# A change to a kernel

A Trainium2 kernel in Tile for eight cores. Each change is traced through the code before it is run; then its result is given, and at the end why.

## The inputs

From the reference program:

~~~python
D_MODEL = 1024
BATCH = 1
SEQ = 512
DEPTH = 2
MLA_HEADS = 8
MLA_Q_LORA = 256
MLA_KV_LORA = 128
MLA_NOPE = 64
MLA_ROPE = 32
MLA_V = 64
MLA_WIDTH = MLA_HEADS * MLA_V
DIFF_HEADS = 4
DIFF_HEAD_DIM = 64
DIFF_WIDTH = DIFF_HEADS * 2 * DIFF_HEAD_DIM
DIFF_ROT = DIFF_HEAD_DIM // 4
ROPE_THETA = 500000.0
Q_BLOCK = 128
DEEPNORM_ALPHA = (2 * DEPTH) ** 0.25
DEEPNORM_BETA = (8 * DEPTH) ** -0.25
LN_EPS = 1e-5
RMS_EPS = 1e-6
IN_SPLITS = (MLA_Q_LORA, MLA_KV_LORA, MLA_ROPE, MLA_WIDTH,
             DIFF_WIDTH, DIFF_WIDTH, DIFF_WIDTH, DIFF_WIDTH, 2 * D_MODEL)
IN_COLS = sum(IN_SPLITS)
kernel_name = "hybrid_mla_diffattn_gated_deepnorm"
_drawn_inputs = setup_float32
def setup_float32(seed: int = 0) -> dict:
    key = jax.random.key(0)
    ks = jax.random.split(key, 16)
    f32 = jnp.float32
    def nrm(k, shape, scale):
        return jax.random.normal(k, shape, f32) * scale
    return {
        "x": jax.random.normal(ks[0], (BATCH, SEQ, D_MODEL), f32),
        "w_in": nrm(ks[1], (DEPTH, D_MODEL, IN_COLS), D_MODEL ** -0.5),
        "g_q": 1.0 + nrm(ks[2], (DEPTH, MLA_Q_LORA), 0.02),
        "w_q_up": nrm(ks[3], (DEPTH, MLA_Q_LORA, MLA_HEADS * (MLA_NOPE + MLA_ROPE)), MLA_Q_LORA ** -0.5),
        "g_kv": 1.0 + nrm(ks[4], (DEPTH, MLA_KV_LORA), 0.02),
        "w_kv_up": nrm(ks[5], (DEPTH, MLA_KV_LORA, MLA_HEADS * (MLA_NOPE + MLA_V)), MLA_KV_LORA ** -0.5),
        "diff_lambda": nrm(ks[6], (DEPTH, 4, DIFF_HEAD_DIM), 0.1),
        "g_diff": 1.0 + nrm(ks[7], (DEPTH, 2 * DIFF_HEAD_DIM), 0.02),
        "w_branch_a": nrm(ks[8], (DEPTH, MLA_WIDTH, D_MODEL), MLA_WIDTH ** -0.5),
        "w_branch_b": nrm(ks[9], (DEPTH, DIFF_WIDTH, D_MODEL), DIFF_WIDTH ** -0.5),
        "b_merge": nrm(ks[10], (DEPTH, 2 * D_MODEL), 0.02),
        "w_out": nrm(ks[11], (DEPTH, D_MODEL, D_MODEL), D_MODEL ** -0.5 * DEEPNORM_BETA),
        "ln_gamma": 1.0 + nrm(ks[12], (DEPTH, D_MODEL), 0.02),
        "ln_beta": nrm(ks[13], (DEPTH, D_MODEL), 0.02),
    }
def setup_float32(seed=0):
    import zlib
    import numpy as np
    out = dict(_drawn_inputs(seed))
    spreads = {}
    factors = {'g_q': 8.0,
     'w_q_up': 3.677,
     'g_kv': 8.0,
     'w_kv_up': 3.32,
     'diff_lambda': 3.052,
     'g_diff': 8.0,
     'w_branch_a': 3.306,
     'b_merge': 8.0}
    for name, (base, spread) in spreads.items():
        noise = np.random.default_rng([zlib.crc32(name.encode()), seed]).standard_normal(out[name].shape)
        drawn = base * np.exp(spread * noise) if base else spread * noise
        out[name] = __import__('jax').numpy.asarray(drawn.astype(out[name].dtype))
    for name, factor in factors.items():
        out[name] = (out[name] * factor).astype(out[name].dtype)
    return out
def setup_inputs():
    return {k: jnp.asarray(v).astype(jnp.bfloat16) for k, v in setup_float32(0).items()}
~~~

## The kernel

This version passes the check below. Parts that the changes do not touch are left out, as marked.

~~~python
import math
import numpy as np
from concourse import mybir
import concourse.bass as bass
from concourse.replica_groups import PhysicalAddress, get_dma_mask_from_physical, logical_to_physical_core_id
BF = mybir.dt.bfloat16
HF = mybir.dt.float16
F32 = mybir.dt.float32
AF = mybir.ActivationFunctionType
ALU = mybir.AluOpType
AX = mybir.AxisListType
ROPE_THETA = 500000.0
ALPHA = 4 ** 0.25
G8 = [list(range(8))]
def input_shard_spec():
    c8 = ("core_a", "core_b", "hbm")
    return {
        "w_q_up": (None, None, c8),
        "w_kv_up": (None, None, c8),
    }
def _angles(half):
    inv = ROPE_THETA ** (-np.arange(half, dtype=np.float32) / np.float32(half))
    return np.arange(512, dtype=np.float32)[:, None] * inv.astype(np.float32)[None, :]
# ... lines 24 to 49 left out
def place(ops, tiles, pools):
    LAT = {True: 0.08, False: 0.2}
# ... lines 52 to 57 left out
    def tail(n):
        if n not in rank:
            rank[n] = by[n][2] + by[n][8] + max([tail(m) + LAT[by[m][1] == by[n][1]] for m in succ[n]], default=0.0)
        return rank[n]
# ... lines 62 to 97 left out
def kernel(tc, ins, outs):
# ... lines 99 to 111 left out
    with tc.sbuf_pool(name="const", bufs=1) as cp, \
# ... lines 113 to 116 left out
            tc.tile_pool(name="ps_s", bufs=4, space=bass.MemoryType.PSUM) as ps_s, \
            tc.tile_pool(name="ps_t", bufs=2, space=bass.MemoryType.PSUM) as ps_t, \
            tc.tile_pool(name="ps_a", bufs=2, space=bass.MemoryType.PSUM) as ps_a:
        def pS():
            return ps_s.tile([128, 512], F32, name="pS", tag="s")
        def pA():
            return ps_a.tile([128, 512], F32, name="pA", tag="a")
        def pT(dt=HF):
            return ps_t.tile([128, 1024], dt, name="pT", tag="t")
# ... lines 126 to 128 left out
        def ld(out, in_):
            if hold[0]:
                held.append((out, in_))
                return
            i = nc.sync.dma_start(out=out, in_=in_)
            if gate[0] is not None:
                tc.add_manual_dep(i.ins, gate[0].ins.name, mybir.DependencyInfo(mybir.DependencyClass.Sync, mybir.DependencyReason.DATA), reason="load order")
        xall = cp.tile([128, 4, 1024], BF, name="xall")
        idb = cp.tile([128, 128], BF, name="idb")
        wc = wp.tile([128, 8, 512], BF, name="wc")
        nc.gpsimd.memset(wc[:, :, 416:512], 0.0)
        def load_c(l):
            for j in range(2):
                ld(out=wc[:, 4 * j:4 * j + 4, 0:416], in_=w_in[l, j * 512:(j + 1) * 512, 0:416].rearrange("(k p) c -> p k c", p=128))
        def load_mla(l):
            w = wp.tile([128, 2, 96], BF, name=f"wqraw{l}")
            ld(out=w[:], in_=ins["w_q_up"][l, :, :].rearrange("(k p) c -> p k c", p=128))
            wkv = wp.tile([128, 128], BF, name=f"wkv{l}")
            ld(out=wkv[:], in_=ins["w_kv_up"][l, :, :])
            return w, wkv
        wqs = [wp.tile([128, 2, 128], BF, name=f"wq{l}") for l in range(2)]
        def prep_mla(l, after=None):
            w, wq = mraw[l][0], wqs[l]
            m_ = [nc.gpsimd.tensor_copy(out=wq[:, :, 0:96], in_=w[:]),
                  nc.gpsimd.tensor_scalar_mul(out=wq[:, :, 96:112], in0=w[:, :, 80:96], scalar1=-1.0),
                  nc.gpsimd.tensor_copy(out=wq[:, :, 112:128], in_=w[:, :, 64:80])]
            if after is not None:
                for i in m_:
                    tc.add_manual_dep(i.ins, after.ins.name, mybir.DependencyInfo(mybir.DependencyClass.NoSync, mybir.DependencyReason.SCHED_ONLY), reason="order")
        bases = (928, 1440, 1952, 2464)
        def load_d(l, j):
            w = wp.tile([128, 8, 128], BF, name=f"wd{j}", tag=f"wd{j}")
            ld(out=w[:], in_=w_in[l, :, bass.ds(hd * 128 + bases[j], 128)].rearrange("(k p) c -> p k c", p=128))
            return w
        def load_ga(l):
            wga = wp.tile([128, 8, 64], BF, name="wga", tag="wga")
            ld(out=wga[:], in_=w_in[l, :, bass.ds(pid * 64 + 416, 64)].rearrange("(k p) c -> p k c", p=128))
            return wga
        def load_gates(l):
            wg = wp.tile([128, 8, 256], BF, name="wg", tag="wg")
            for j in range(2):
                ld(out=wg[:, 4 * j:4 * j + 4, :], in_=w_in[l, j * 512:(j + 1) * 512, bass.ds(pid * 256 + 2976, 256)].rearrange("(k p) c -> p k c", p=128))
            return wg
        def load_branches(l):
            wbb = wp.tile([128, 4, 1024], BF, name="wbb", tag="wbb")
            for j in range(2):
                ld(out=wbb[:, 2 * j:2 * j + 2, :], in_=ins["w_branch_b"][l, j * 256:(j + 1) * 256, :].rearrange("(h v) c -> v h c", v=128))
            wba = wp.tile([128, 4, 1024], BF, name="wba", tag="wba")
            for j in range(2):
                ld(out=wba[:, 2 * j:2 * j + 2, :], in_=ins["w_branch_a"][l, j * 256:(j + 1) * 256, :].rearrange("(h v) c -> v h c", v=128))
            return wba, wbb
        def load_out(l):
            wo = wp2.tile([128, 8, 1024], BF, name="wo", tag="wo")
            for j in range(4):
                ld(out=wo[:, 2 * j:2 * j + 2, :], in_=ins["w_out"][l, j * 256:(j + 1) * 256, :].rearrange("(k p) c -> p k c", p=128))
            return wo
        load_c(0)
        cs = cp.tile([128, 2, 512], HF, name="cs")
        nc.gpsimd.memset(cs[:, 0, :], 1.0)
        nc.gpsimd.memset(cs[:, 1, :], 0.0)
        ld(out=idb[:], in_=idb_d[:, :])
        xo = cp.tile([128, 512], BF, name="xo")
        ld(out=xo[:], in_=ins["x"][0, bass.ds(pid * 64, 64), :].rearrange("t (h c) -> (t h) c", h=2))
        krt = cp.tile([128, 64], F32, name="krt")
        gqk = cp.tile([128, 2, 256], BF, name="gqk")
        nc.gpsimd.memset(gqk[64:128, :, 128:256], 0.0)
        for t in range(4):
            ld(out=xall[:, t, :], in_=ins["x"][0, t * 128:(t + 1) * 128, :])
            if t == 1:
                ld(out=krt[64:128, :], in_=kr_d[bass.ds(pid * 64, 64), :])
            if t == 2:
                ld(out=gqk[0:64, :, :].rearrange("p l c -> p (l c)"), in_=ins["g_q"][:, :].rearrange("l c -> (l c)").partition_broadcast(64))
        ld(out=gqk[64:128, :, 0:128], in_=ins["g_kv"][:, :].rearrange("l c -> (l c)").partition_broadcast(64).rearrange("p (l c) -> p l c", l=2))
        hmat = cp.tile([128, 4, 128], HF, name="hmat")
        ld(out=hmat[:], in_=hm_d[:, :, :])
# ... lines 204 to 210 left out
        tm = cp.tile([128, 512], F32, name="tm")
        nc.gpsimd.memset(tm[0:64, :], 1.0 / math.sqrt(96.0))
        ld(out=tm[64:128, :], in_=tm_d[:, :])
        hold[0] = True
# ... lines 215 to 217 left out
        dl = cp.tile([128, 2, 4, 64], BF, name="dl")
        ld(out=dl[:], in_=ins["diff_lambda"][:, :, :].rearrange("l a d -> (l a d)").partition_broadcast(128))
        gdr = cp.tile([128, 2, 128], BF, name="gdr")
        ld(out=gdr[:], in_=ins["g_diff"][:, :].rearrange("l d -> (l d)").partition_broadcast(128))
        bmr = cp.tile([128, 2, 2], BF, name="bmr")
# ... lines 223 to 227 left out
        pmat = cp.tile([128, 2, 128], HF, name="pmat")
        ld(out=pmat[:], in_=pm_d[:, :, :])
        pair = cp.tile([128, 128], F32, name="pair")
        ld(out=pair[:], in_=pair_d[:, :])
        lng = cp.tile([128, 2, 2, 512], BF, name="lng")
        wo = load_out(0)
        hold[0] = False
        def release(after):
            gate[0] = after
            for o, i in held:
                ld(out=o, in_=i)
            gate[0] = None
        negh = cp.tile([128, 2], F32, name="negh")
        nc.gpsimd.memset(negh[:], -0.5)
        ybs = [cp.tile([128, 8, 64], HF, name=f"ybs{l}") for l in range(2)]
        for l in range(2):
            nc.gpsimd.memset(ybs[l][:], 0.0)
        yhl = [cp.tile([128, 2, 64], HF, name=f"yhl{t}") for t in range(4)]
        for t in range(4):
            nc.gpsimd.memset(yhl[t][:], 0.0)
        wz = cp.tile([128, 512], BF, name="wz")
        nc.vector.memset(wz[:], 0.0)
        og = [cp.tile([128, 8, 256], BF, name=f"og{b}") for b in range(2)]
        for b in range(2):
            nc.vector.memset(og[b][:], 0.0)
        def warm(T, n, w=512):
            for _ in range(n):
                nc.tensor.matmul(T[:, 0:w], lhsT=wz[:, 0:128], rhs=wz[:, 0:w], start=True, stop=True)
        order = tc.manual_schedule(engines={mybir.EngineType.PE, mybir.EngineType.DVE, mybir.EngineType.Activation})
        order.__enter__()
        pid_t = nc.tensor.partition_id()
        pid_v = nc.vector.partition_id()
        par_s = nc.scalar.partition_id() % 2
        par_v = pid_v % 2
        par_t = pid_t % 2
        C = pA()
        warm(C, 10, 256)
        nc.vector.memset(C[0:64, 256:257], 16e-3)
        xTo0 = cp.tile([128, 8, 64], BF, name="xTo0")
        tp_ = pT(BF)
        for j in range(4):
            nc.tensor.transpose(tp_[:, j * 128:(j + 1) * 128], xo[:, j * 128:(j + 1) * 128], idb[:])
        nc.vector.tensor_copy(out=xTo0[:].rearrange("p (k h) f -> p k h f", h=2), in_=tp_[:, 0:512].rearrange("p (k f h) -> p k h f", k=4, h=2))
        xT = cp.tile([128, 8, 512], BF, name="xT0", tag="xTbig")
        def x_tr(T, t):
            for k in range(8):
                nc.tensor.transpose(T[:, k * 128:(k + 1) * 128], xall[:, t, k * 128:(k + 1) * 128], idb[:])
        def x_ev(T, t):
            iv = T[:].rearrange("p (k f) -> p k f", k=8)
            (nc.scalar.copy if t == 3 else nc.vector.tensor_copy)(out=xT[:, :, t * 128:(t + 1) * 128], in_=iv)
        def xt_tile():
            return ps_s.tile([128, 1024], BF, name="xt", tag="s")
        warm(C, 3, 256)
        xt0 = xt_tile()
        x_tr(xt0, 0)
        x_ev(xt0, 0)
        warm(C, 1, 256)
        def c_mm(C, lhs, wc, KO, i0, n):
            i = i0
            for k in range(8):
                for h in range(2):
                    nc.tensor.matmul(C[h * 64:(h + 1) * 64, 0:256], lhsT=lhs(k), rhs=wc[:, KO[k], h * 256:(h + 1) * 256], start=i == 0, stop=i == n - 1)
                i += 1
        colls, blocks, arrive = {}, {}, []
        def enter(key, outs_, n):
            blocks[key] = tc.collective(replica_groups=G8, shared_outs=[o[:] for o in outs_], sems=n, stream=key)
            colls[key] = blocks[key].__enter__()
        def close(key):
            blocks[key].__exit__(None, None, None)
        def a2a(dst, src, i):
            cc = colls["y"]
            inc = cc.remote_dma_broadcast_einops(dst, src, remote_sem=cc.sems[i], rearrange="R P S F -> S P R F")
            arrive.append((i, inc, dst))
        KT = [(k % 2) * 4 + k // 2 for k in range(8)]
        KO = list(range(8))
        c_mm(C, lambda k: xTo0[:, k, :], wc, KT, 0, 8)
        bmh = cp.tile([128, 2, 2], F32, name="bmh")
        kvc = cp.tile([128, 129], F32, name="kvc")
        nc.vector.memset(kvc[64:128, 128:129], math.sqrt(128e-6))
        ob = [cp.tile([128, 129], F32, name=f"ob{u}") for u in range(2)]
        for u in range(2):
            nc.vector.memset(ob[u][:, 128:129], math.sqrt(128e-5))
        gds = cp.tile([128, 2, 128], F32, name="gds")
        lam_init = [0.8 - 0.6 * math.exp(-0.3 * i) for i in range(2)]
        lpr = cp.tile([128, 2, 2, 64], F32, name="lpr")
        dlv = dl[:].rearrange("p l (a b) d -> p l a b d", b=2)
        nlam = cp.tile([128, 2], F32, name="nlam")
        lsum = cp.tile([128, 4], F32, name="lsum")
        lexp = cp.tile([128, 4], F32, name="lexp")
        late, khi = {}, []
        vd_last = [None]
        def load_ln(l):
            for i, nm in enumerate(("ln_gamma", "ln_beta")):
                for h in range(2):
                    ld(out=lng[h * 64:(h + 1) * 64, l, i, :], in_=ins[nm][l, h * 512:(h + 1) * 512].partition_broadcast(64))
        def late_loads(after):
            gate[0] = after
            late["wba"], late["wbb"] = load_branches(1)
            late["wo"] = load_out(1)
            gate[0] = None
        for l in range(2):
            last = l == 1
            nv = 1 if last else 2
            junk = sp.tile([128, 384], BF, name="junk")
            junkd = sp.tile([128, 129], BF, name="junkd")
            wq_d, wk_d, wv_d, wgb = wd
            wkv = mraw[l][1]
            def X(k, a=0, n=512):
                return xT[:, k, a:a + n] if l == 0 else xT[k // 4][:, k % 4, a:a + n]
            def xq(k, a=0, n=256):
                return (xT[:, k, :] if l == 0 else xT[k // 4][:, k % 4, :])[:, bass.ds(par_t * 256 + a, n)]
            ops = []
            def op(name, eng, dur, deps, fn, rel=0.0, alloc=None, uses=(), lat=0.0):
                ops.append((name, eng, dur, tuple(deps), fn, rel, alloc, tuple(uses), lat))
            PS = {}
            PM = 0.263
            YP = 128
            GD = HF if last else F32
            R = dict(q=7.2, kdb=0.0, qd=4.0, vd=9.0, ga=9.8, gb=11.3, gm=13.0) if l == 0 else dict(q=0.0, kdb=1.5, qd=0.0, vd=2.0, ga=2.0, gb=2.0, gm=2.0)
            qk = sp.tile([128, 768], HF, name="qk")
            qkc = sp.tile([128, 768], HF, name="qkc")
            qks = sp.tile([128, 768], HF, name="qks")
            qkr = sp.tile([128, 768], HF, name="qkr")
            ds = [sp.tile([128, 2], F32, name=f"ds{u}") for u in range(2)]
            rs = [sp.tile([128, 1], F32, name=f"rs{t}") for t in range(4)]
            rr = [sp.tile([128, 1], F32, name=f"rr{t}") for t in range(4)]
            gts = [sp.tile([128, 8, 64], GD, name=f"gts{l}{j}") for j in range(2)]
            gtg = [sp.tile([128, 8, 64], GD, name=f"gtg{l}{j}") for j in range(2)]
            o2 = [sp.tile([128, 128], F32, name=f"o2{u}") for u in range(2)]
            dr = [sp.tile([128, 2], F32, name=f"dr{u}") for u in range(2)]
            obm = [sp.tile([128, 1], F32, name=f"obm{u}") for u in range(2)]
            obr = [sp.tile([128, 1], F32, name=f"obr{u}") for u in range(2)]
            yb = [sp.tile([128, 128], HF, name=f"yb{u}") for u in range(2)]
            gsab = sp.tile([128, 512], F32, name="gsab")
            th = sp.tile([128, 512], F32, name="th")
            VD = sp.tile([128, 4, 128], HF, name="VD")
            V = sp.tile([128, 2, 256], HF, name="V")
            kh = sp.tile([128, 512], HF, name="kh")
            qh = sp.tile([128, 512], HF, name="qh")
            kl = sp.tile([128, 512], HF, name="kl")
            qf = sp.tile([128, 512], F32, name="qf")
            ql = sp.tile([128, 512], HF, name="ql")
            yas = sp.tile([YP, 8, 64], HF, name=f"yas{l}")
            yag = cp.tile([YP, 8, 64], HF, name=f"yag{l}")
            ybg = cp.tile([128, 8, 64], HF, name="ybg", tag="ybg")
            cg = sp.tile([128, 2, 2, 2, 512], HF, name="cg")
            mm_ = nc.tensor.matmul
            qs = bass.ds(par_v * 256, 256)
            ms = [sp.tile([128, 1], F32, name="ms")]
            rstd = sp.tile([128, 1], F32, name="rstd")
            ra = sp.tile([128, 32], F32, name="ra")
            rb = sp.tile([128, 32], F32, name="rb")
            cl = sp.tile([128, 256], F32, name="cl")
            chl = sp.tile([128, 2, 256], HF, name="chl")
            csend = sp.tile([128, 4 * nv, 64], HF, name=f"csend{l}")
            op("csq", "A", 0.45, [], lambda: nc.scalar.activation(out=junk[0:64, 0:257], in_=C[0:64, 0:257], func=AF.Square, scale=1.0 / 16.0, accum_out=ms[0][0:64, :]))
            def f():
                nc.vector.tensor_copy(out=kvc[64:128, 0:128], in_=C[64:128, 0:128])
                nc.vector.scalar_tensor_tensor(out=junkd[64:128, :], in0=kvc[64:128, :], scalar=1.0 / 128.0, in1=kvc[64:128, :], op0=ALU.mult, op1=ALU.mult, accum_out=ms[0][64:128, :])
            op("ckq", "D", 0.4, [], f)
            pw = []
            op("crs", "G", 0.55, ["csq", "ckq"], lambda: pw.append(nc.gpsimd.tensor_tensor(out=rstd[:], in0=ms[0][:], in1=negh[:, 0:1], op=ALU.pow)))
            def f():
                nc.vector.tensor_mul(out=ra[64:128, :], in0=C[64:128, 128:160], in1=krt[64:128, 0:32])
                nc.vector.tensor_mul(out=rb[64:128, 0:16], in0=C[64:128, 144:160], in1=krt[64:128, 32:48])
                nc.vector.tensor_mul(out=rb[64:128, 16:32], in0=C[64:128, 128:144], in1=krt[64:128, 48:64])
                for c in (192, 224):
                    nc.vector.tensor_add(out=cl[64:128, c:c + 32], in0=ra[64:128, :], in1=rb[64:128, :])
            op("ckr", "D", 0.6, ["ckq"], f)
            def f():
                nc.vector.scalar_tensor_tensor(out=cl[:, 0:192], in0=C[:, 0:192], scalar=rstd[:], in1=gqk[:, l, 0:192], op0=ALU.mult, op1=ALU.mult)
                nc.vector.scalar_tensor_tensor(out=cl[0:64, 192:256], in0=C[0:64, 192:256], scalar=rstd[0:64, :], in1=gqk[0:64, l, 192:256], op0=ALU.mult, op1=ALU.mult)
                nc.vector.tensor_copy(out=chl[:, 0, :], in_=cl[:])
                if not last:
                    nc.vector.tensor_sub(out=chl[:, 1, :], in0=cl[:], in1=chl[:, 0, :])
            op("ccl", "D", 1.15, ["crs", "ckr"], f)
            def f():
                for s in range(nv):
                    for j in range(2):
                        o = (s * 2 + j) * 128
                        nc.tensor.transpose(PS["ct"][:, o:o + 128], chl[:, s, j * 128:(j + 1) * 128], idh)
            op("ctr", "P", 0.3, ["ccl"], f, alloc=("t", "ct"), uses=["ct"])
            def f():
                cs_i = nc.scalar.copy(out=csend[:], in_=PS["ct"][:, 0:256 * nv].rearrange("p (k f) -> p k f", k=4 * nv))
                cc = colls["c"]
                inc = cc.remote_dma_broadcast_einops(cg[:, 0:nv].rearrange("p s j g (r f) -> p (s j g) r f", r=8), csend[:], remote_sem=cc.sems[0], repeat="R p k f -> S p k R f")
                cc.wait_inc(cc.sems[0], inc, acquire=[cg[:, 0:nv]])
                close("c")
                enter("y", [yag, ybg] + gtg, 4)
                if l == 0:
                    release(cs_i)
                else:
                    gate[0] = cs_i
                    late["wg"] = load_gates(1)
                    gate[0] = None
            op("cg", "A", 0.5, ["ctr"], f, uses=["ct"], lat=2.4 if last else 3.9)
            def f():
                for k in range(4):
                    mm_(PS["KD"][:], lhsT=wk_d[:, KO[k], :], rhs=X(k), start=k == 0, stop=False)
            if l == 0:
                for t in range(1, 4):
                    op(f"xt{t}", "P", 0.5, [f"xt{t - 1}"] if t > 1 else [], lambda t=t: x_tr(PS[f"xt{t}"], t), rel=(0.0, 0.0, 0.5, 1.5)[t], alloc=("s", f"xt{t}", xt_tile), uses=[f"xt{t}"])
                    op(f"xc{t}", "A" if t == 3 else "D", 0.95 if t == 3 else 0.6, [f"xt{t}"], lambda t=t: x_ev(PS[f"xt{t}"], t), uses=[f"xt{t}"])
                op("kw", "P", 0.6, ["xt3"], lambda: warm(PS["KD"], 2), rel=2.0, alloc=("s", "KD"), uses=["KD"])
                op("kw4", "P", 0.3, ["kw", "ctr"], lambda: warm(PS["KD"], 1), uses=["KD"])
                op("kda", "P", 4 * PM, ["kw4", "xc1", "xc2", "xc3"], f, rel=3.4, uses=["KD"])
            else:
                op("kda", "P", 4 * PM, [], f, alloc=("s", "KD"), uses=["KD"])
            def f():
                for k in range(4, 8):
                    mm_(PS["KD"][:], lhsT=wk_d[:, KO[k], :], rhs=X(k), start=False, stop=k == 7)
            op("kdb", "P", 4 * PM, ["kda"], f, rel=R["kdb"], uses=["KD"])
            op("kde", "A", 0.5, ["kdb"], lambda: nc.scalar.copy(out=qk[:, 256:768], in_=PS["KD"][:]), uses=["KD"])
            for h in range(2):
                def f(h=h):
                    for k in range(4 * h, 4 * h + 4):
                        mm_(PS["QD"][:, 0:256], lhsT=wq_d[:, KO[k], :], rhs=xq(k), start=k == 0, stop=k == 7)
                op(("qda", "qd")[h], "P", 2.1 * PM, ["kda"] if h == 0 else ["qda", "kdb"], f, rel=R["qd"] if l == 0 or h == 0 else 1.5, alloc=("s", "QD") if h == 0 else None, uses=["QD"])
            op("qde", "D", 0.35, ["qd"], lambda: nc.vector.tensor_scalar_mul(out=qk[:, 0:256], in0=PS["QD"][:, 0:256], scalar1=0.125), uses=["QD"])
# ... lines 447 to 454 left out
            for t in range(4):
                def f(t=t):
                    for k in range(8):
                        vd_last[0] = mm_(PS["VD"][:, t * 128:(t + 1) * 128], lhsT=X(k, t * 128, 128), rhs=wv_d[:, KO[k], :], start=k == 0, stop=k == 7)
                    if l == 1 and t == 2:
                        late_loads(vd_last[0])
                op(f"vd{t}", "P", 0.53, [f"vd{t - 1}"] if t else ["kdb"], f, rel=R["vd"], alloc=("a", "VD") if t == 0 else None, uses=["VD"])
            op("vde", "A", 0.5, ["vd3"], lambda: nc.scalar.copy(out=VD[:], in_=PS["VD"][:].rearrange("p (t v) -> p t v", t=4)), uses=["VD"])
            for t in range(4):
                def f(t=t):
                    for k in range(8):
                        mm_(PS["G"][:, t * 64:(t + 1) * 64], lhsT=X(k, t * 128, 128), rhs=wga[:, KO[k], :], start=k == 0, stop=k == 7)
                op(f"ga{t}", "P", 0.3, [f"ga{t - 1}"] if t else ["vd0"], f, rel=R["ga"], alloc=("a", "G") if t == 0 else None, uses=["G"])
            for u in range(2):
                def f(u=u):
                    for k in range(8):
                        mm_(PS["G"][:, 256 + u * 128:256 + (u + 1) * 128], lhsT=xq(k, u * 128, 128), rhs=wgb[:, KO[k], :], start=k == 0, stop=k == 7)
                op(f"gb{u}", "P", 0.53, ["ga3" if u == 0 else "gb0"], f, rel=R["gb"], uses=["G"])
            op("gth", "A", 0.5, ["gb1"], lambda: nc.scalar.activation(out=th[:], in_=PS["G"][:], func=AF.Tanh, scale=0.5), uses=["G"])
            op("gs", "D", 0.6, ["gth"], lambda: nc.vector.scalar_tensor_tensor(out=gsab[:], in0=th[:], scalar=1.0, in1=PS["G"][:], op0=ALU.add, op1=ALU.mult), uses=["G"])
            gsb = sp.tile([128, 256], F32, name="gsb")
            def f():
                for u in range(2):
                    nc.gpsimd.tensor_mul(out=gsb[:, u * 128:(u + 1) * 128], in0=gsab[:, 256 + u * 128:256 + (u + 1) * 128], in1=gds[:, l, :])
            op("gsb", "G", 0.85, ["gs"] + (["lam1"] if l == 0 else []), f)
            def soft_ops(n, sdep, rs_ap, out_key, ev):
                st_ = {}
                def f1():
                    st_["nm"] = pp.tile([128, 1], F32, name="nm", tag="nm")
                    nc.vector.reduce_max(st_["nm"][:], PS[n][:], axis=AX.X, negate=True)
                def f2():
                    st_["P"] = pp.tile([128, 512], HF, name="P", tag="P")
                    nc.scalar.activation(out=st_["P"][:], in_=PS[n][:], func=AF.Exp, bias=st_["nm"][:], accum_out=rs_ap)
                def f3():
                    for k in range(4):
                        nc.tensor.transpose(PS["T" + n][:, k * 128:(k + 1) * 128], st_["P"][:, k * 128:(k + 1) * 128], idh)
                def f4():
                    st_["PT"] = pp.tile([128, 4, 128], HF, name="PT", tag="PT")
                    iv = PS["T" + n][:, 0:512].rearrange("p (k f) -> p k f", k=4)
                    if ev == "A":
                        nc.scalar.copy(out=st_["PT"][:], in_=iv)
                    else:
                        nc.vector.tensor_copy(out=st_["PT"][:], in_=iv)
                op("x" + n, "D", 0.6, [sdep], f1, uses=[n])
                op("e" + n, "A", 0.67, ["x" + n], f2, uses=[n])
# ... lines 500 to 506 left out
                    def f(u=u, m=m, n=n):
                        ml_ = slice(m * 64, (m + 1) * 64)
                        mm_(PS[n][:], lhsT=qkr[ml_, u * 128:(u + 1) * 128], rhs=qkr[ml_, 256:768], start=True, stop=True)
                    op("m" + n, "P", PM, ["ka", "qa"] + (["mS00"] if n != "S00" else []), f, alloc=("s", n), uses=[n])
                    st_ = soft_ops(n, "m" + n, ds[u][:, m:m + 1], "p" + n, "D")
                    def f(u=u, m=m, st_=st_):
                        o = u * 256 + m * 128
                        for k in range(4):
                            mm_(PS[f"OD{u}"][:, o:o + 128], lhsT=st_["PT"][:, k, :], rhs=VD[:, k, :], start=k == 0, stop=k == 3)
                    op(f"v{n}", "P", 0.26, ["p" + n, "vde"] + ([f"v{sdst[-1]}"] if m else ["ga0"]), f, alloc=(("a", "s")[u], f"OD{u}") if not m else None, uses=[f"OD{u}"])
                    sdst.append(n)
            def f():
                i = 0
                for s in range(nv):
                    for j in range(2):
                        mm_(PS["Q"][:], lhsT=wq[:, j, :], rhs=cg[:, s, j, 0, :], start=i == 0, stop=i == 2 * nv - 1)
                        i += 1
            op("q", "P", 2 * nv * PM, ["cg", "wqp"], f, rel=R["q"], alloc=("s", "Q"), uses=["Q"])
            def f():
                for s in range(nv):
                    mm_(PS["K"][0:64, :], lhsT=wkv[:, 0:64], rhs=cg[:, s, 0, 1, :], start=s == 0, stop=s == nv - 1)
            op("k", "P", nv * PM, ["q"], f, alloc=("s", "K"), uses=["K"])
            def f():
                for t in range(4):
                    for s in range(nv):
                        mm_(PS["VO"][:, t * 64:(t + 1) * 64], lhsT=cg[:, s, 0, 1, t * 128:(t + 1) * 128], rhs=wkv[:, 64:128], start=s == 0, stop=s == nv - 1)
            op("v", "P", 0.3, ["k"], f, alloc=("s", "VO"), uses=["VO"])
            op("khr", "G", 0.6, ["cg"], lambda: nc.gpsimd.tensor_copy(out=kh[64:128, :], in_=cg[64:128, 0, 1, 1, :]), rel=R["q"])
            if last:
                op("qh", "D", 0.6, ["q"], lambda: nc.vector.tensor_mul(out=qh[:], in0=PS["Q"][:], in1=tm[:]), uses=["Q"])
                op("kh", "A", 0.5, ["k"], lambda: nc.scalar.copy(out=kh[0:64, :], in_=PS["K"][0:64, :]), uses=["K"])
                sdeps = ["qh", "kh", "khr"]
            else:
                op("qf", "D", 0.6, ["q"], lambda: nc.vector.tensor_mul(out=qf[:], in0=PS["Q"][:], in1=tm[:]), uses=["Q"])
                op("qh", "A", 0.5, ["qf"], lambda: nc.scalar.copy(out=qh[:], in_=qf[:]))
                op("kh", "A", 0.5, ["k"], lambda: nc.scalar.copy(out=kh[0:64, :], in_=PS["K"][0:64, :]), uses=["K"])
                op("kl", "D", 0.6, ["kh"], lambda: nc.vector.tensor_sub(out=kl[0:64, :], in0=PS["K"][0:64, :], in1=kh[0:64, :]), uses=["K"])
                op("klr", "G", 0.6, ["khr"], lambda: khi.append(nc.gpsimd.tensor_copy(out=kl[64:128, :], in_=cg[64:128, 1, 1, 1, :])))
                op("ql", "D", 0.6, ["qh"], lambda: nc.vector.tensor_sub(out=ql[:], in0=qf[:], in1=qh[:]))
                sdeps = ["qh", "kh", "khr", "kl", "klr", "ql"]
            def f():
                nc.scalar.copy(out=V[:, 0, :], in_=PS["VO"][:, 0:256])
            op("vh", "A", 0.27, ["v"], f, uses=["VO"])
            if not last:
                op("vl", "D", 0.35, ["vh"], lambda: nc.vector.tensor_sub(out=V[:, 1, :], in0=PS["VO"][:, 0:256], in1=V[:, 0, :]), uses=["VO"])
            for t in range(4):
                n = f"M{t}"
                def f(t=t, n=n):
                    sl = slice(t * 128, (t + 1) * 128)
                    mm_(PS[n][:], lhsT=qh[:, sl], rhs=kh[:], start=True, stop=last)
                    if not last:
                        mm_(PS[n][:], lhsT=qh[:, sl], rhs=kl[:], start=False, stop=False)
                        mm_(PS[n][:], lhsT=ql[:, sl], rhs=kh[:], start=False, stop=True)
                op("m" + n, "P", PM if last else 3 * PM, sdeps + (["v"] if t == 3 else []), f, alloc=("s", n), uses=[n])
                st_ = soft_ops(n, "m" + n, rs[t][:], "p" + n, "A" if t == 3 else "D")
                def f(t=t, st_=st_):
                    i = 0
                    for k in range(4):
                        for s in range(nv):
                            mm_(PS[f"O{t % 2}"][:, t * 64:(t + 1) * 64], lhsT=st_["PT"][:, k, :], rhs=V[:, s, k * 64:(k + 1) * 64], start=i == 0, stop=i == 4 * nv - 1)
                            i += 1
                op("v" + n, "P", 0.13 * nv, ["p" + n, "vh" if last else "vl"] + ([f"y{t - 2}"] if t > 1 else []), f, alloc=("s", f"O{t}") if t < 2 else None, uses=[f"O{t % 2}"])
                def f(t=t):
                    Ot = PS[f"O{t % 2}"][:, t * 64:(t + 1) * 64]
                    nc.vector.scalar_tensor_tensor(out=yhl[t][:, bass.ds(par_v, 1), :].rearrange("p o v -> p (o v)"), in0=Ot, scalar=rr[t][:], in1=gsab[:, t * 64:(t + 1) * 64], op0=ALU.mult, op1=ALU.mult)
# ... lines 572 to 574 left out
                def f(h=h):
                    for t in (2 * h, 2 * h + 1):
                        nc.tensor.transpose(PS[f"ya{h}"][0:YP, (t % 2) * 128:(t % 2 + 1) * 128], yhl[t][:].rearrange("p o v -> p (o v)"), idh)
                op(f"yt{h}", "P", 0.14, ["y0", "y1", "pM3"] if h == 0 else ["y2", "y3", "yt0"], f, alloc=("t", f"ya{h}"), uses=[f"ya{h}"])
            op("ye0", "A", 0.27, ["yt0"], lambda: nc.scalar.copy(out=yas[:, 0:4, :], in_=PS["ya0"][0:YP, 0:256].rearrange("p (s f) -> p s f", s=4)), uses=["ya0"])
            def f():
                nc.vector.tensor_copy(out=yas[:, 4:8, :], in_=PS["ya1"][0:YP, 0:256].rearrange("p (s f) -> p s f", s=4))
                a2a(yag[:], yas[:], 0)
            op("ye1", "D", 0.2, ["yt1", "ye0"], f, uses=["ya1"], lat=5.0)
            for u in range(2):
                def f(u=u):
                    nc.vector.reciprocal(dr[u][:], ds[u][:])
                    nc.vector.tensor_scalar_mul(out=dr[u][:, 1:2], in0=dr[u][:, 1:2], scalar1=nlam[:, l:l + 1])
                op(f"dr{u}", "D", 0.25, [f"eS{u}0", f"eS{u}1", "lam"], f)
                op(f"o2{u}", "A", 0.26, [f"dr{u}", f"vS{u}1"], lambda u=u: nc.scalar.activation(out=o2[u][:], in_=PS[f"OD{u}"][:, u * 256 + 128:u * 256 + 256], func=AF.Copy, scale=dr[u][:, 1:2]), uses=[f"OD{u}"])
                op(f"ob{u}", "D", 0.27, [f"o2{u}"], lambda u=u: nc.vector.scalar_tensor_tensor(out=ob[u][:, 0:128], in0=PS[f"OD{u}"][:, u * 256:u * 256 + 128], scalar=dr[u][:, 0:1], in1=o2[u][:], op0=ALU.mult, op1=ALU.add), uses=[f"OD{u}"])
                op(f"oq{u}", "A", 0.3, [f"ob{u}"], lambda u=u: nc.scalar.activation(out=junk[:, 0:129], in_=ob[u][:], func=AF.Square, scale=1.0 / math.sqrt(128.0), accum_out=obm[u][:]))
                def f(u=u):
                    nc.gpsimd.tensor_tensor(out=obr[u][:], in0=obm[u][:], in1=negh[:, 0:1], op=ALU.pow)
                op(f"or{u}", "G", 0.55, [f"oq{u}"], f)
                op(f"yb{u}", "D", 0.27, [f"or{u}", "gsb"], lambda u=u: nc.vector.scalar_tensor_tensor(out=yb[u][:], in0=ob[u][:, 0:128], scalar=obr[u][:], in1=gsb[:, u * 128:(u + 1) * 128], op0=ALU.mult, op1=ALU.mult))
            def f():
                for u in range(2):
                    nc.tensor.transpose(PS["yb"][:, u * 128:(u + 1) * 128], yb[u][:], idh)
            op("ybt", "P", 0.14, ["yb0", "yb1"], f, alloc=("t", "yb"), uses=["yb"])
            def f():
                ye = nc.scalar.copy(out=ybs[l][:, bass.ds(par_s * 4, 4), :], in_=PS["yb"][:, 0:256].rearrange("p (s f) -> p s f", s=4))
                a2a(ybg[:], ybs[l][:], 1)
                if l == 1:
                    gate[0] = ye
                    load_ln(1)
                    gate[0] = None
# ... lines 607 to 609 left out
                    def f(j=j, q_=q_):
                        for k in (q_,):
                            mm_(PS[f"GM{j}"][:], lhsT=(late["wg"] if last else wg)[:, KO[k], j * 128:(j + 1) * 128], rhs=X(k), start=k == 0, stop=k == 7)
                    prev = [f"gm{j}{q_ - 1}"] if q_ else (["yt1", "gm07"] if j else ["k"])
                    op(f"gm{j}{q_}", "P", PM, prev, f, rel=R["gm"], alloc=("s", f"GM{j}") if q_ == 0 else None, uses=[f"GM{j}"])
                def f(j=j):
                    nc.scalar.activation(out=gts[j][:], in_=PS[f"GM{j}"][:].rearrange("p (s f) -> p s f", s=8), func=AF.Tanh, scale=0.5, bias=bmh[:, l, j:j + 1])
                    a2a(gtg[j][:], gts[j][:], 2 + j)
                op(f"gt{j}", "A", 0.57, [f"gm{j}7"] + (["lam1"] if l == 0 else []), f, uses=[f"GM{j}"], lat=0.0 if j == 0 else 2.0)
            wq = wqs[l]
            if l == 0:
                op("wqp", "G", 0.7, ["crs"], lambda: prep_mla(0, pw[0]), rel=4.5)
                def f():
                    for i in range(2):
                        m_ = nc.gpsimd.tensor_mul(out=lpr[:, i], in0=dlv[:, i, :, 0, :], in1=dlv[:, i, :, 1, :])
                        tc.add_manual_dep(m_.ins, khi[0].ins.name, mybir.DependencyInfo(mybir.DependencyClass.NoSync, mybir.DependencyReason.SCHED_ONLY), reason="order")
                op("lam0", "G", 0.8, ["klr"], f, rel=17.0)
                def f():
                    m_ = nc.gpsimd.tensor_scalar_mul(out=bmh[:], in0=bmr[:], scalar1=0.5)
                    tc.add_manual_dep(m_.ins, khi[0].ins.name, mybir.DependencyInfo(mybir.DependencyClass.NoSync, mybir.DependencyReason.SCHED_ONLY), reason="order")
                    prep_mla(1, khi[0])
                    for i in range(2):
                        m_ = nc.gpsimd.tensor_scalar_mul(out=gds[:, i, :], in0=gdr[:, i, :], scalar1=1.0 - lam_init[i])
                        tc.add_manual_dep(m_.ins, khi[0].ins.name, mybir.DependencyInfo(mybir.DependencyClass.NoSync, mybir.DependencyReason.SCHED_ONLY), reason="order")
                op("lam1", "G", 2.0, ["lam0"], f)
                def f():
                    nc.vector.reduce_sum(lsum[:], lpr[:].rearrange("p l a d -> p (l a) d"), axis=AX.X)
                    nc.scalar.activation(out=lexp[:], in_=lsum[:], func=AF.Exp)
                    for i in range(2):
                        nc.vector.tensor_sub(out=nlam[:, i:i + 1], in0=lexp[:, 2 * i + 1:2 * i + 2], in1=lexp[:, 2 * i:2 * i + 1])
                        nc.vector.tensor_scalar_add(out=nlam[:, i:i + 1], in0=nlam[:, i:i + 1], scalar1=-lam_init[i])
# ... lines 641 to 652 left out
            else:
                xT = [cp.tile([128, 4, 512], HF, name=f"xT1{b}") for b in range(2)]
# ... lines 655 to 657 left out
            SPLIT = 384
            OUT = [pA(), pA()]
            cols = [slice(0, SPLIT), slice(SPLIT, 512)]
            wid = [SPLIT, 512 - SPLIT]
            for b in range(2):
# ... lines 663 to 666 left out
                else:
                    nc.tensor.matmul(o_, lhsT=hmat[:, 2, :], rhs=x1h[:, cols[b]], start=True, stop=False)
                    nc.tensor.matmul(o_, lhsT=hmat[:, 2, :], rhs=x1l[:, cols[b]], start=False, stop=False)
                    nc.tensor.matmul(o_, lhsT=hmat[:, 3, :], rhs=x1h[:, cols[b]], start=False, stop=False)
            mb = sp.tile([128, 2, 4, 64], F32, name="mb")
            ma = sp.tile([128, 2, 4, 64], F32, name="ma")
            mh = [sp.tile([128, 4, 64], HF, name=f"mh{b}") for b in range(2)]
            ZA = [None, None]
            yap = sp.tile([128, 4, 64], HF, name="yap")
            ybo = sp.tile([128, 4, 64], HF, name="ybo")
            ZB = [pS(), pS()]
# ... lines 678 to 680 left out
            for b in range(2):
                ZA[b] = pS()
                for d in range(4):
                    c0 = (2 * d + b) * 128
                    for r in range(4):
                        i_ = nc.tensor.matmul(ZA[b][:, d * 64:(d + 1) * 64], lhsT=wba[:, r, c0:c0 + 128], rhs=yap[:, r, :], start=r == 0, stop=r == 3)
                if b == 0:
                    za_i = i_
                for d in range(4):
                    c0 = (2 * d + b) * 128
                    for h in range(4):
                        nc.tensor.matmul(ZB[b][:, d * 64:(d + 1) * 64], lhsT=wbb[:, h, c0:c0 + 128], rhs=ybo[:, h, :], start=h == 0, stop=h == 3)
            if l == 0:
                gate[0] = za_i
# ... lines 695 to 701 left out
            for b in range(2):
                zv = [z[b][:, 0:256].rearrange("p (d f) -> p d f", d=4) for z in (ZA, ZB)]
                nc.vector.scalar_tensor_tensor(out=ma[:, b], in0=gtg[b][:, 0:4, :], scalar=1.0, in1=zv[0], op0=ALU.add, op1=ALU.mult)
                nc.vector.scalar_tensor_tensor(out=mb[:, b], in0=gtg[b][:, 4:8, :], scalar=1.0, in1=zv[1], op0=ALU.add, op1=ALU.mult)
                nc.vector.tensor_add(out=mh[b][:], in0=ma[:, b], in1=mb[:, b])
            def out_mm(b, o):
                for r in range(4):
                    for h in range(2):
                        c0 = h * 512 + (SPLIT if b else 0)
                        nc.tensor.matmul(OUT[b][h * 64:(h + 1) * 64, 0:wid[b]], lhsT=mh[o][:, r, :], rhs=wo[:, 2 * r + o, c0:c0 + wid[b]], start=False, stop=o == 1 and r == 3)
            out_mm(0, 0)
            out_mm(1, 0)
            SP = pS()
            W = pS()
            for b in range(2):
                out_mm(b, 1)
            sm = [sp.tile([128, 1], F32, name=f"sm{b}") for b in range(2)]
            sq = [sp.tile([128, 1], F32, name=f"sq{b}") for b in range(2)]
# ... lines 720 to 725 left out
            warm(W, 2, 256)
            nc.tensor.matmul(SP[:, 1:2], lhsT=pair[:], rhs=sq[0][:], start=True, stop=False)
            nc.tensor.matmul(SP[:, 0:1], lhsT=pair[:], rhs=sm[1][:], start=False, stop=False)
            nc.tensor.matmul(SP[:, 1:2], lhsT=pair[:], rhs=sq[1][:], start=False, stop=False)
            nc.tensor.matmul(SP[:, 0:1], lhsT=pair[:], rhs=sm[0][:], start=False, stop=True)
            mu = sp.tile([128, 1], F32, name="mu")
            mu2 = sp.tile([128, 1], F32, name="mu2")
            var = sp.tile([128, 1], F32, name="var")
            nc.vector.tensor_copy(out=mu[:], in_=SP[:, 0:1])
            nc.vector.tensor_mul(out=mu2[:], in0=mu[:], in1=mu[:])
            nc.vector.scalar_tensor_tensor(out=var[:], in0=SP[:, 1:2], scalar=16e-5, in1=mu2[:], op0=ALU.add, op1=ALU.subtract)
            warm(W, 0 if last else 7)
            rst = sp.tile([128, 1], F32, name="rst")
            nc.gpsimd.tensor_tensor(out=rst[:], in0=var[:], in1=negh[:, 0:1], op=ALU.pow)
            zc = sp.tile([128, 512], F32, name="zc")
            for b in range(2):
                nc.vector.scalar_tensor_tensor(out=zc[:, cols[b]], in0=OUT[b][:, 0:wid[b]], scalar=mu[:], in1=lng[:, l, 0, cols[b]], op0=ALU.subtract, op1=ALU.mult)
            halves = [slice(0, 256), slice(256, 512)]
            if last:
                xf = [sp.tile([128, 256], BF, name=f"xf{b}") for b in range(2)]
                for b, hs in enumerate(halves):
                    nc.vector.scalar_tensor_tensor(out=xf[b][:], in0=zc[:, hs], scalar=rst[:], in1=lng[:, l, 1, hs], op0=ALU.mult, op1=ALU.add)
                order.__exit__(None, None, None)
                cc = colls["o"]
# ... lines 750 to 766 left out
            else:
                x1h = cp.tile([128, 512], HF, name="x1h")
                x1l = cp.tile([128, 512], HF, name="x1l")
                xTl = [cp.tile([128, 4, 64], HF, name=f"xTl{b}") for b in range(2)]
                xTh = [cp.tile([128, 4, 64], HF, name=f"xTh{b}") for b in range(2)]
                cc = colls["x"]
                for b, hs in enumerate(halves):
                    tx = pT()
                    nc.vector.scalar_tensor_tensor(out=x1h[:, hs], in0=zc[:, hs], scalar=rst[:], in1=lng[:, l, 1, hs], op0=ALU.mult, op1=ALU.add)
                    for j in range(2):
                        nc.tensor.transpose(tx[:, j * 128:(j + 1) * 128], x1h[:, b * 256 + j * 128:b * 256 + (j + 1) * 128], idh)
                    xc_i = nc.scalar.copy(out=xTh[b][:], in_=tx[:, 0:256].rearrange("p (k f) -> p k f", k=4))
                    inc = cc.remote_dma_broadcast_einops(xT[b][:].rearrange("p k (r f) -> p k r f", r=8), xTh[b][:], remote_sem=cc.sems[b], repeat="R p k f -> S p k R f")
                for b in range(2):
                    cc.wait_inc(cc.sems[b], inc, acquire=[xT[b][:]])
                close("x")
                gate[0] = xc_i
                wd1[2] = load_d(1, 2)
                wd1[3] = load_d(1, 3)
                gate[0] = None
                C = pA()
                nc.vector.memset(C[0:64, 256:257], 16e-3)
                KO = KT
                for hs in halves:
                    nc.vector.scalar_tensor_tensor(out=zc[:, hs], in0=zc[:, hs], scalar=rst[:], in1=lng[:, l, 1, hs], op0=ALU.mult, op1=ALU.add)
                    nc.vector.tensor_sub(out=x1l[:, hs], in0=zc[:, hs], in1=x1h[:, hs])
                c_mm(C, lambda k: xTh[k // 4][:, k % 4, :], wc, KO, 0, 16)
                for b, hs in enumerate(halves):
                    tx = pT()
                    for j in range(2):
                        nc.tensor.transpose(tx[:, j * 128:(j + 1) * 128], x1l[:, b * 256 + j * 128:b * 256 + (j + 1) * 128], idh)
                    nc.scalar.copy(out=xTl[b][:], in_=tx[:, 0:256].rearrange("p (k f) -> p k f", k=4))
                c_mm(C, lambda k: xTl[k // 4][:, k % 4, :], wc, KO, 8, 16)
                wd, wga = wd1, wga1
~~~

## The check

Each version is built for the chip and then run in the instruction-level simulator with its race detector on. The run must end, and the outputs must be finite and agree with the reference within bounds. A version can fail by a data race, a semaphore race, a deadlock, NaN or inf, wrong values, a read of memory that it has not written, or a refusal by the build. The simulator fills memory that was never written with NaN and refuses most reads of bytes that still belong to an earlier tile. Tile gives a tile its slot at its first write; tiles of one tag take their slots in the order in which the code first writes them, while other ready work may be reordered; a deadlock over slots is found when the kernel is built.

## Change 1, to the kernel above

~~~diff
--- before.py
+++ after.py
@@ -191,7 +191,6 @@
         ld(out=xo[:], in_=ins["x"][0, bass.ds(pid * 64, 64), :].rearrange("t (h c) -> (t h) c", h=2))
         krt = cp.tile([128, 64], F32, name="krt")
         gqk = cp.tile([128, 2, 256], BF, name="gqk")
-        nc.gpsimd.memset(gqk[64:128, :, 128:256], 0.0)
         for t in range(4):
             ld(out=xall[:, t, :], in_=ins["x"][0, t * 128:(t + 1) * 128, :])
             if t == 1:
@@ -261,6 +260,7 @@
         par_v = pid_v % 2
         par_t = pid_t % 2
         C = pA()
+        C2 = pA()
         warm(C, 10, 256)
         nc.vector.memset(C[0:64, 256:257], 16e-3)
         xTo0 = cp.tile([128, 8, 64], BF, name="xTo0")
@@ -274,7 +274,7 @@
                 nc.tensor.transpose(T[:, k * 128:(k + 1) * 128], xall[:, t, k * 128:(k + 1) * 128], idb[:])
         def x_ev(T, t):
             iv = T[:].rearrange("p (k f) -> p k f", k=8)
-            (nc.scalar.copy if t == 3 else nc.vector.tensor_copy)(out=xT[:, :, t * 128:(t + 1) * 128], in_=iv)
+            (nc.scalar.copy if t in (1, 3) else nc.vector.tensor_copy)(out=xT[:, :, t * 128:(t + 1) * 128], in_=iv)
         def xt_tile():
             return ps_s.tile([128, 1024], BF, name="xt", tag="s")
         warm(C, 3, 256)
@@ -282,11 +282,11 @@
         x_tr(xt0, 0)
         x_ev(xt0, 0)
         warm(C, 1, 256)
-        def c_mm(C, lhs, wc, KO, i0, n):
+        def c_mm(lhs, wc, KO, i0, n):
             i = i0
             for k in range(8):
                 for h in range(2):
-                    nc.tensor.matmul(C[h * 64:(h + 1) * 64, 0:256], lhsT=lhs(k), rhs=wc[:, KO[k], h * 256:(h + 1) * 256], start=i == 0, stop=i == n - 1)
+                    nc.tensor.matmul((C, C2)[h][h * 64:(h + 1) * 64, 0:256], lhsT=lhs(k), rhs=wc[:, KO[k], h * 256:(h + 1) * 256], start=i == 0, stop=i == n - 1)
                 i += 1
         colls, blocks, arrive = {}, {}, []
         def enter(key, outs_, n):
@@ -300,8 +300,10 @@
             arrive.append((i, inc, dst))
         KT = [(k % 2) * 4 + k // 2 for k in range(8)]
         KO = list(range(8))
-        c_mm(C, lambda k: xTo0[:, k, :], wc, KT, 0, 8)
+        c_mm(lambda k: xTo0[:, k, :], wc, KT, 0, 8)
         bmh = cp.tile([128, 2, 2], F32, name="bmh")
+        cl = cp.tile([128, 256], F32, name="cl")
+        nc.vector.memset(cl[64:128, 128:192], 0.0)
         kvc = cp.tile([128, 129], F32, name="kvc")
         nc.vector.memset(kvc[64:128, 128:129], math.sqrt(128e-6))
         ob = [cp.tile([128, 129], F32, name=f"ob{u}") for u in range(2)]
@@ -377,30 +379,29 @@
             rstd = sp.tile([128, 1], F32, name="rstd")
             ra = sp.tile([128, 32], F32, name="ra")
             rb = sp.tile([128, 32], F32, name="rb")
-            cl = sp.tile([128, 256], F32, name="cl")
             chl = sp.tile([128, 2, 256], HF, name="chl")
             csend = sp.tile([128, 4 * nv, 64], HF, name=f"csend{l}")
             op("csq", "A", 0.45, [], lambda: nc.scalar.activation(out=junk[0:64, 0:257], in_=C[0:64, 0:257], func=AF.Square, scale=1.0 / 16.0, accum_out=ms[0][0:64, :]))
             def f():
-                nc.vector.tensor_copy(out=kvc[64:128, 0:128], in_=C[64:128, 0:128])
+                nc.vector.tensor_copy(out=kvc[64:128, 0:128], in_=C2[64:128, 0:128])
                 nc.vector.scalar_tensor_tensor(out=junkd[64:128, :], in0=kvc[64:128, :], scalar=1.0 / 128.0, in1=kvc[64:128, :], op0=ALU.mult, op1=ALU.mult, accum_out=ms[0][64:128, :])
             op("ckq", "D", 0.4, [], f)
             pw = []
             op("crs", "G", 0.55, ["csq", "ckq"], lambda: pw.append(nc.gpsimd.tensor_tensor(out=rstd[:], in0=ms[0][:], in1=negh[:, 0:1], op=ALU.pow)))
             def f():
-                nc.vector.tensor_mul(out=ra[64:128, :], in0=C[64:128, 128:160], in1=krt[64:128, 0:32])
-                nc.vector.tensor_mul(out=rb[64:128, 0:16], in0=C[64:128, 144:160], in1=krt[64:128, 32:48])
-                nc.vector.tensor_mul(out=rb[64:128, 16:32], in0=C[64:128, 128:144], in1=krt[64:128, 48:64])
+                nc.vector.tensor_mul(out=ra[64:128, :], in0=C2[64:128, 128:160], in1=krt[64:128, 0:32])
+                nc.vector.tensor_mul(out=rb[64:128, 0:16], in0=C2[64:128, 144:160], in1=krt[64:128, 32:48])
+                nc.vector.tensor_mul(out=rb[64:128, 16:32], in0=C2[64:128, 128:144], in1=krt[64:128, 48:64])
                 for c in (192, 224):
                     nc.vector.tensor_add(out=cl[64:128, c:c + 32], in0=ra[64:128, :], in1=rb[64:128, :])
             op("ckr", "D", 0.6, ["ckq"], f)
             def f():
-                nc.vector.scalar_tensor_tensor(out=cl[:, 0:192], in0=C[:, 0:192], scalar=rstd[:], in1=gqk[:, l, 0:192], op0=ALU.mult, op1=ALU.mult)
-                nc.vector.scalar_tensor_tensor(out=cl[0:64, 192:256], in0=C[0:64, 192:256], scalar=rstd[0:64, :], in1=gqk[0:64, l, 192:256], op0=ALU.mult, op1=ALU.mult)
+                nc.vector.scalar_tensor_tensor(out=cl[64:128, 0:128], in0=C2[64:128, 0:128], scalar=rstd[64:128, :], in1=gqk[64:128, l, 0:128], op0=ALU.mult, op1=ALU.mult)
+                nc.vector.scalar_tensor_tensor(out=cl[0:64, :], in0=C[0:64, 0:256], scalar=rstd[0:64, :], in1=gqk[0:64, l, :], op0=ALU.mult, op1=ALU.mult)
                 nc.vector.tensor_copy(out=chl[:, 0, :], in_=cl[:])
                 if not last:
                     nc.vector.tensor_sub(out=chl[:, 1, :], in0=cl[:], in1=chl[:, 0, :])
-            op("ccl", "D", 1.15, ["crs", "ckr"], f)
+            op("ccl", "D", 1.15, ["crs", "ckr"] + (["xc2"] if l == 0 else []), f)
             def f():
                 for s in range(nv):
                     for j in range(2):
@@ -408,7 +409,7 @@
                         nc.tensor.transpose(PS["ct"][:, o:o + 128], chl[:, s, j * 128:(j + 1) * 128], idh)
             op("ctr", "P", 0.3, ["ccl"], f, alloc=("t", "ct"), uses=["ct"])
             def f():
-                cs_i = nc.scalar.copy(out=csend[:], in_=PS["ct"][:, 0:256 * nv].rearrange("p (k f) -> p k f", k=4 * nv))
+                cs_i = nc.vector.tensor_copy(out=csend[:], in_=PS["ct"][:, 0:256 * nv].rearrange("p (k f) -> p k f", k=4 * nv))
                 cc = colls["c"]
                 inc = cc.remote_dma_broadcast_einops(cg[:, 0:nv].rearrange("p s j g (r f) -> p (s j g) r f", r=8), csend[:], remote_sem=cc.sems[0], repeat="R p k f -> S p k R f")
                 cc.wait_inc(cc.sems[0], inc, acquire=[cg[:, 0:nv]])
@@ -420,14 +421,14 @@
                     gate[0] = cs_i
                     late["wg"] = load_gates(1)
                     gate[0] = None
-            op("cg", "A", 0.5, ["ctr"], f, uses=["ct"], lat=2.4 if last else 3.9)
+            op("cg", "D", 0.35, ["ctr"], f, uses=["ct"], lat=2.4 if last else 3.9)
             def f():
                 for k in range(4):
                     mm_(PS["KD"][:], lhsT=wk_d[:, KO[k], :], rhs=X(k), start=k == 0, stop=False)
             if l == 0:
                 for t in range(1, 4):
                     op(f"xt{t}", "P", 0.5, [f"xt{t - 1}"] if t > 1 else [], lambda t=t: x_tr(PS[f"xt{t}"], t), rel=(0.0, 0.0, 0.5, 1.5)[t], alloc=("s", f"xt{t}", xt_tile), uses=[f"xt{t}"])
-                    op(f"xc{t}", "A" if t == 3 else "D", 0.95 if t == 3 else 0.6, [f"xt{t}"], lambda t=t: x_ev(PS[f"xt{t}"], t), uses=[f"xt{t}"])
+                    op(f"xc{t}", "A" if t != 2 else "D", 0.95 if t != 2 else 0.6, [f"xt{t}"] + (["ckr"] if t == 2 else []), lambda t=t: x_ev(PS[f"xt{t}"], t), uses=[f"xt{t}"])
                 op("kw", "P", 0.6, ["xt3"], lambda: warm(PS["KD"], 2), rel=2.0, alloc=("s", "KD"), uses=["KD"])
                 op("kw4", "P", 0.3, ["kw", "ctr"], lambda: warm(PS["KD"], 1), uses=["KD"])
                 op("kda", "P", 4 * PM, ["kw4", "xc1", "xc2", "xc3"], f, rel=3.4, uses=["KD"])
@@ -785,16 +786,17 @@
                 wd1[3] = load_d(1, 3)
                 gate[0] = None
                 C = pA()
+                C2 = pA()
                 nc.vector.memset(C[0:64, 256:257], 16e-3)
                 KO = KT
                 for hs in halves:
                     nc.vector.scalar_tensor_tensor(out=zc[:, hs], in0=zc[:, hs], scalar=rst[:], in1=lng[:, l, 1, hs], op0=ALU.mult, op1=ALU.add)
                     nc.vector.tensor_sub(out=x1l[:, hs], in0=zc[:, hs], in1=x1h[:, hs])
-                c_mm(C, lambda k: xTh[k // 4][:, k % 4, :], wc, KO, 0, 16)
+                c_mm(lambda k: xTh[k // 4][:, k % 4, :], wc, KO, 0, 16)
                 for b, hs in enumerate(halves):
                     tx = pT()
                     for j in range(2):
                         nc.tensor.transpose(tx[:, j * 128:(j + 1) * 128], x1l[:, b * 256 + j * 128:b * 256 + (j + 1) * 128], idh)
                     nc.scalar.copy(out=xTl[b][:], in_=tx[:, 0:256].rearrange("p (k f) -> p k f", k=4))
-                c_mm(C, lambda k: xTl[k // 4][:, k % 4, :], wc, KO, 8, 16)
+                c_mm(lambda k: xTl[k // 4][:, k % 4, :], wc, KO, 8, 16)
                 wd, wga = wd1, wga1
~~~

### Trace

1. Hunks, in order.
 - The memset of `gqk[64:128, :, 128:256]` is removed.
 - `C2 = pA()` is added, a second tile of tag "a" (`bufs=2`).
 - `x_ev` runs t=1 on ScalarE.
 - `c_mm` drops its C argument and writes `(C, C2)[h]`.
 - `cl` moves from `sp` to `cp`, and a zero memset of `cl[64:128, 128:192]` is added.
 - `ckq` and `ckr` read C2. `ccl` is split by partition half and gains dep `xc2` in layer 0.
 - `csend` is copied by VectorE, and op `cg` is on "D".
 - `xc1` goes to "A"; `xc2` gains dep `ckr`.
 - A second `C2 = pA()` is taken at the end of layer 0.

2. Names. Does `c_mm` use the right tiles in each layer? It assigns neither name, so it closes over `kernel`'s `C` and `C2`. The first call follows the top `C2 = pA()`. The other two follow `C = pA()` and `C2 = pA()` in the else branch. Layer 1's ops run after that rebinding, so they see the new pair. All three calls have lost the `C` argument.

3. Accumulation bits in layer 0: `c_mm(..., 0, 8)`.
 - k=0: h=0 writes C[0:64, 0:256] with start, and h=1 writes C2[64:128, 0:256] with start.
 - k=3: neither starts. k=7: i=7, both stop.

 A start clears bits over its bank and the quadrants written, as the Trainium skill's PSUM page says. Here that is quadrants 0-1 of C and 2-3 of C2, with one group in each. The `warm` matmuls on C come earlier on TensorE.

 At the end of layer 0, i runs 0..7, then 8..15. Only i=0 starts. The transposes between go to `pT` banks. The partial sums survive.

4. Column 256 of C. `nc.vector.memset(C[0:64, 256:257], 16e-3)` writes data only. A later start clears bits, not data, and no matmul covers column 256. `csq` reads C[0:64, 0:257]: 0..255 from the matmuls, 256 from the memset. All written.

5. Unwritten halves. In layer 1, C[64:128] and C2[0:64] are never written. Are they read? `ckq` reads C2[64:128, 0:128]; `ckr` reads C2[64:128, 128:160] and its sub-ranges. `ccl` reads C2[64:128, 0:128] and C[0:64, 0:256]. None of these reads touches an unwritten half.

6. Coverage of `cl`, which `nc.vector.tensor_copy(out=chl[:, 0, :], in_=cl[:])` reads whole.
 - Partitions 0-63: columns 0..255 by the second `scalar_tensor_tensor`.
 - Partitions 64-127: 0..127 by the first, 128..191 by the new memset, 192..223 and 224..255 by `ckr`'s two trips.

 In layer 1 no write hits 128..191, and `cl` is now one `cp` tile outside the loop, so the zeros persist. Previously those columns were C times a zero `gqk`, also zero. Layer 1's `ckr` rewrites 192..255 after layer 0's reads by `chl`; both are on VectorE and Tile tracks the dependency. The tile is 1 KiB per partition and only changes pool, so a space sum is not needed.

7. The removed `gqk` memset. Bytes [64:128, l, 128:256] are now never written. The printed reads are `gqk[64:128, l, 0:128]`, loaded from `g_kv`, and `gqk[0:64, l, :]`, loaded from `g_q`. Neither reaches the gap. Omitted lines cannot be checked for another reader.

8. Operand rules. The first `ccl` instruction takes one PSUM tensor, with `rstd[64:128, :]` and `gqk[64:128, ...]` both starting in quadrant 2. The second starts everything at 0. `ckr` has one PSUM input and `krt[64:128]`. Each instruction has at most one PSUM tensor input and one SBUF tensor input, so the two-SBUF-input quadrant hang does not arise. ScalarE copying bf16 PSUM to bf16 SBUF is a legal read.

9. Slots of tag "a". Order of first writes: C, C2, VD, G, OD0, OUT[0], OUT[1], C, C2, VD, ... With C and C2 filling both slots, VD's first write must wait for a release. Can that release depend on VD?
 - Layer 0: `vd0` depends on `kdb`, `kda`, `kw4`, `ctr`, `ccl`. So every reader of C and C2 precedes it.
 - Layer 1: `kda` has no dep, so `vd0` may sit ahead of `ctr` on TensorE. The release needs `csq` (ScalarE, no deps), `ckq`, `ckr`, `crs` and `ccl`. None needs a TensorE op later than `c_mm`. One cycle would be a VectorE op that depends on VD issued ahead of `ccl`. The chain to `gs` passes `ga`, `gb` and `gth`, and the chain to `ob` passes `vde` and the softmax. `ccl` is ready near 1.5 us while `vd0` has rel 2.0. The body of `place` is partly left out, but these deps leave no cycle in view.

10. The second C, C2. Their slots were OUT[0] and OUT[1], whose last printed reads are the `zc` loop on VectorE, for both b. The memset of C follows it on VectorE, and `c_mm` follows on TensorE. The intervening transposes need `x1h`, which is made from `zc`. Nothing loops back.

11. New op edges in layer 0: `ckq`→`ckr`→`xc2`→`ccl`→`ctr`→`kw4`→`kda`, and `xt2`→`xc2`. Does `xt2` or `xt3` wait on `ctr`? `xt2` depends on `xt1`, and `xt3` on `xt2`. xt0..xt3 fill the four "s" slots and KD takes xt0's, freed by the VectorE `x_ev` before the loop. `kw` does not wait for `xc2`, so there is no cycle. `ccl` names `xc2` before its `op` call; `q` already names `wqp`, added later, so forward names resolve.

12. `csend` on VectorE. The copy reads PS["ct"] after `ctr` and writes fp16 from fp16 PSUM. The remote DMA reads `csend` as a tracked tile. `ye1` likewise sends after a VectorE copy, so the source engine is not tied to the send. `release(cs_i)` only uses the instruction as a Sync dep for loads. The `wait_inc`, semaphore index and count are unchanged.

13. `xc1` on ScalarE writes xT[:, :, 128:256], disjoint from VectorE's slices 0 and 2. `kda` lists xc1, xc2 and xc3, and Tile orders the reads.

14. Weighing. No fault was found. The riskiest new access is VD's first write, with both "a" slots held by C and C2. It closes on `op("ccl", "D", 1.15, ["crs", "ckr"] + (["xc2"] if l == 0 else []), f)`, which needs no later TensorE work in layer 1 and precedes `vd0` in layer 0. The whole read of `cl` closes on the new memset. The remaining doubt is in the omitted `place` lines and possible omitted readers. The forecast is a pass.

Verdict before the run: it passes the check (chance of passing: 88 in 100).

### Result

The version passed the check.

## Why change 1 passed

A near version read memory that it had not written, or went out of bounds:

~~~text
concourse.bass_interp.WorkerFailure: Worker process crashed during simulation: 1 (exit code 1), 2 (exit code 1), 3 (exit code 1), 4 (exit code 1), 5 (exit code 1), 6 (exit code 1), 7 (exit code 1), 8 (exit code 1)
Worker 1 raised RuntimeError: Attempt to read data for sbuf tensor cl_311 (id: 104) accessed memory that's partially uninitialized
(The other workers' errors are in this exception's `raised`, and on stderr.)
~~~

From that version to this one:

~~~diff
--- before.py
+++ after.py
@@ -303,4 +303,6 @@
         c_mm(lambda k: xTo0[:, k, :], wc, KT, 0, 8)
         bmh = cp.tile([128, 2, 2], F32, name="bmh")
+        cl = cp.tile([128, 256], F32, name="cl")
+        nc.vector.memset(cl[64:128, 128:192], 0.0)
         kvc = cp.tile([128, 129], F32, name="kvc")
         nc.vector.memset(kvc[64:128, 128:129], math.sqrt(128e-6))
@@ -378,5 +380,4 @@
             ra = sp.tile([128, 32], F32, name="ra")
             rb = sp.tile([128, 32], F32, name="rb")
-            cl = sp.tile([128, 256], F32, name="cl")
             chl = sp.tile([128, 2, 256], HF, name="chl")
             csend = sp.tile([128, 4 * nv, 64], HF, name=f"csend{l}")
~~~

The place most easily broken is `nc.vector.tensor_copy(out=chl[:, 0, :], in_=cl[:])`, which reads all 256 columns of all 128 partitions. Before the change, `out=cl[:, 0:192]` covered columns 128 to 191 of partitions 64 to 127, multiplying C by the zeros of `nc.gpsimd.memset(gqk[64:128, :, 128:256], 0.0)`. The change removes that memset and narrows the lower-half write to `out=cl[64:128, 0:128]`; `ckr` adds 192 to 255. Columns 128 to 191 of that half are left with no writer in `ccl` or `ckr`.

`nc.vector.memset(cl[64:128, 128:192], 0.0)` fills exactly that gap. Taking `cl` once from `cp`, outside the layer loop, keeps the zeros for layer 1, whose ops never write those columns.

The near version takes `cl` from `sp` in each layer and has no memset. Its message, a read of "sbuf tensor cl_311" that is "partially uninitialized", names the tile but not the instruction. The printed readers of `cl` are that `tensor_copy` and the `tensor_sub` on `cl[:]`, and the `tensor_copy` runs first, since the `tensor_sub` reads its output `chl[:, 0, :]`. The deciding rule, that every byte a `tensor_copy` reads must have been written, comes from the checker's message.

The two "a" slots held by C and C2 close on dependencies: in layer 0 `vd0` follows `kdb`, `kda`, `kw4` and `ctr`, hence `ccl`; in layer 1 the readers of C and C2 need no later TensorE op.

On a chip. No chip run of this version is shown, and a pass in the simulator leaves that open.

The trace in hindsight. Step 6 decided it: it added up the writers of `cl` by partition half, found columns 128..191 of partitions 64 to 127 filled only by the new memset, and saw that the `cp` tile keeps the zeros into layer 1.

Step 8 is false in "Each instruction has at most one PSUM tensor input and one SBUF tensor input": `ckr`'s `tensor_add` takes `ra[64:128, :]` and `rb[64:128, :]`, two SBUF inputs, and the `tensor_sub` takes `cl[:]` and `chl[:, 0, :]`. Each pair starts at the same partition, so the hazard is still absent.

Step 9 rested partly on the left-out body of `place`, and step 7 left unseen readers of `gqk` open. The pass settles both doubts for the simulator.

Step 11 lists a whole chain as "New op edges in layer 0", but only `ckr`→`xc2` and `xc2`→`ccl` are new; the other edges, `xt2`→`xc2` among them, stood before the change. Its finding that there is no cycle holds.

To carry over. When a whole-tile write is split so that each part covers only useful columns, add up the writers of the destination per partition half against every whole-tile read, and check that a one-time fill lives in a tile that outlasts the loop.
